# Start-up section before the first head: PE warm-up matmuls, and the order of the norm, rotary-angle and table work on ACT, Pool and DVE

A Trainium2 kernel in raw Bass, reviewed for correctness before it was run.

## The reference

~~~python
import math
import jax, jax.numpy as jnp
from jax import lax
import numpy as np
D_MODEL = 1024
BATCH = 1
SEQ = 1024
DEPTH = 1
DA_HEADS = 4
DA_HALF = 64
DA_VDIM = 2 * DA_HALF
DA_WIDTH = DA_HEADS * DA_VDIM
ROPE_THETA = 500000.0
ROPE_DIM = DA_HALF // 4
QBLK = 128
RET_HEADS = 4
RET_KDIM = 128
RET_VDIM = 128
RET_WIDTH = RET_HEADS * RET_VDIM
RET_THETA = 10000.0
RCHUNK = 128
SPLIT_SIZES = [DA_WIDTH, DA_WIDTH, DA_WIDTH,
               RET_HEADS * RET_KDIM, RET_HEADS * RET_KDIM, RET_WIDTH, RET_WIDTH,
               D_MODEL, D_MODEL]
IN_COLS = sum(SPLIT_SIZES)
N_GROUPS = 4
EXPERTS_PER_GROUP = 8
N_EXPERTS = N_GROUPS * EXPERTS_PER_GROUP
TOP_K = 2
EXPERT_FF = 512
MOE_BLOCK = 128
EPS = 1e-6
kernel_name = "hybrid_diffattn_retention_hiermoe"
def rms_norm(x, g):
    xf = x.astype(jnp.float32)
    y = xf * lax.rsqrt(jnp.mean(xf * xf, axis=-1, keepdims=True) + EPS)
    return (y * g.astype(jnp.float32)).astype(x.dtype)
def apply_rope(x, positions, rot_dim, theta):
    half = rot_dim // 2
    freqs = jnp.power(jnp.float32(theta), -2.0 * jnp.arange(half, dtype=jnp.float32) / rot_dim)
    ang = positions.astype(jnp.float32)[..., None] * freqs
    ang = ang.reshape(ang.shape[:2] + (1,) * (x.ndim - 3) + (half,))
    cos, sin = jnp.cos(ang), jnp.sin(ang)
    xf = x.astype(jnp.float32)
    x1, x2, rest = xf[..., :half], xf[..., half:rot_dim], xf[..., rot_dim:]
    out = jnp.concatenate([x1 * cos - x2 * sin, x2 * cos + x1 * sin, rest], axis=-1)
    return out.astype(x.dtype)
def diff_attention(q, k, v, lam):
    B, S, H, _, d = q.shape
    nb = S // QBLK
    scale = 1.0 / math.sqrt(d)
    qb = q.reshape(B, nb, QBLK, H, 2, d).transpose(1, 0, 2, 3, 4, 5)
    kpos = jnp.arange(S)
    def one_block(args):
        qblk, i = args
        s = jnp.einsum('bqhcd,bkhcd->bhcqk', qblk, k).astype(jnp.float32) * scale
        qpos = i * QBLK + jnp.arange(QBLK)
        mask = kpos[None, :] <= qpos[:, None]
        p = jax.nn.softmax(jnp.where(mask, s, -jnp.inf), axis=-1)
        a = p[:, :, 0] - lam * p[:, :, 1]
        return jnp.einsum('bhqk,bkhe->bqhe', a.astype(v.dtype), v)
    o = lax.map(one_block, (qb, jnp.arange(nb)))
    return o.transpose(1, 0, 2, 3, 4).reshape(B, S, H, v.shape[-1])
def retention(q, k, v):
    B, S, H, dk = q.shape
    dv = v.shape[-1]
    C = RCHUNK
    nc = S // C
    log_g = jnp.log1p(-jnp.exp2(-5.0 - jnp.arange(H, dtype=jnp.float32)))
    idx = jnp.arange(C, dtype=jnp.float32)
    rel = idx[:, None] - idx[None, :]
    dmask = jnp.where(rel[None] >= 0, jnp.exp(jnp.maximum(rel, 0.0)[None] * log_g[:, None, None]), 0.0)
    zeta = jnp.exp((C - 1 - idx)[None, :] * log_g[:, None])
    xi = jnp.exp((idx + 1.0)[None, :] * log_g[:, None])
    g_chunk = jnp.exp(C * log_g)
    qc = q.reshape(B, nc, C, H, dk)
    kc = k.reshape(B, nc, C, H, dk)
    vc = v.reshape(B, nc, C, H, dv)
    s = jnp.einsum('bnihd,bnjhd->bnhij', qc, kc) * dmask
    o_intra = jnp.einsum('bnhij,bnjhe->bnihe', s, vc)
    kv = jnp.einsum('bnjhd,hj,bnjhe->nbhde', kc, zeta, vc)
    def step(r, kv_n):
        return g_chunk[None, :, None, None] * r + kv_n, r
    _, r_prev = lax.scan(step, jnp.zeros((B, H, dk, dv), jnp.float32), kv)
    o_cross = jnp.einsum('bnihd,hi,nbhde->bnihe', qc, xi, r_prev)
    return (o_intra + o_cross).reshape(B, S, H, dv)
def hier_moe(h, w_gr, b_gr, w_er, b_er, w_gate, w_up, w_down):
    B, S, D = h.shape
    N = B * S
    hf = h.reshape(N, D)
    gl = (hf @ w_gr + b_gr).astype(jnp.float32)
    g_idx = jnp.argmax(gl, axis=-1)
    p_g = jnp.take_along_axis(jax.nn.softmax(gl, axis=-1), g_idx[:, None], axis=1)[:, 0]
    el = (hf @ w_er + b_er).astype(jnp.float32).reshape(N, N_GROUPS, EXPERTS_PER_GROUP)
    el_sel = jnp.take_along_axis(el, g_idx[:, None, None], axis=1)[:, 0]
    top_v, top_i = lax.top_k(el_sel, TOP_K)
    w = jax.nn.softmax(top_v, axis=-1) * p_g[:, None]
    e_flat = (g_idx[:, None] * EXPERTS_PER_GROUP + top_i).reshape(-1).astype(jnp.int32)
    w_flat = w.reshape(-1)
    NK = N * TOP_K
    order = jnp.argsort(e_flat)
    e_s = e_flat[order]
    t_s = (order // TOP_K).astype(jnp.int32)
    w_s = w_flat[order]
    counts = jnp.zeros((N_EXPERTS,), jnp.int32).at[e_flat].add(1)
    padded = ((counts + MOE_BLOCK - 1) // MOE_BLOCK) * MOE_BLOCK
    pad_end = jnp.cumsum(padded)
    pad_start = pad_end - padded
    start = jnp.cumsum(counts) - counts
    dest = pad_start[e_s] + jnp.arange(NK, dtype=jnp.int32) - start[e_s]
    P = NK + N_EXPERTS * MOE_BLOCK
    nblk = P // MOE_BLOCK
    row_tok = jnp.zeros((P,), jnp.int32).at[dest].set(t_s)
    row_w = jnp.zeros((P,), jnp.float32).at[dest].set(w_s)
    blk_expert = jnp.clip(jnp.searchsorted(pad_end, jnp.arange(nblk, dtype=jnp.int32) * MOE_BLOCK, side='right'),
                          0, N_EXPERTS - 1)
    xs = hf[row_tok].reshape(nblk, MOE_BLOCK, D)
    def expert_block(args):
        xb, eid = args
        a = xb @ w_gate[eid]
        u = xb @ w_up[eid]
        return (jax.nn.silu(a) * u) @ w_down[eid]
    ys = lax.map(expert_block, (xs, blk_expert)).reshape(P, D)
    out = jnp.zeros((N, D), h.dtype).at[row_tok].add(ys * row_w[:, None].astype(h.dtype))
    return out.reshape(B, S, D)
def setup_inputs(seed: int = 0) -> dict:
    key = jax.random.key(seed)
    ks = jax.random.split(key, 24)
    nrm = lambda k, shape, fan: jax.random.normal(k, shape, jnp.float32) * fan ** -0.5
    gain = lambda k, shape: 1.0 + 0.02 * jax.random.normal(k, shape, jnp.float32)
    L = DEPTH
    x = jax.random.normal(ks[0], (BATCH, SEQ, D_MODEL), jnp.float32)
    offsets = jax.random.randint(ks[1], (BATCH, 1), 0, 1024, jnp.int32)
    positions = (offsets + jnp.arange(SEQ, dtype=jnp.int32)[None, :]).astype(jnp.int32)
    return {
        "x": x,
        "positions": positions,
        "norm1_g": gain(ks[2], (L, D_MODEL)),
        "w_in": nrm(ks[3], (L, D_MODEL, IN_COLS), D_MODEL),
        "q_norm_g": gain(ks[4], (L, DA_HALF)),
        "k_norm_g": gain(ks[5], (L, DA_HALF)),
        "lambda_q1": 0.1 * jax.random.normal(ks[6], (L, DA_HALF), jnp.float32),
        "lambda_k1": 0.1 * jax.random.normal(ks[7], (L, DA_HALF), jnp.float32),
        "lambda_q2": 0.1 * jax.random.normal(ks[8], (L, DA_HALF), jnp.float32),
        "lambda_k2": 0.1 * jax.random.normal(ks[9], (L, DA_HALF), jnp.float32),
        "diff_subln_g": gain(ks[10], (L, DA_VDIM)),
        "ret_gn_g": gain(ks[11], (L, RET_WIDTH)),
        "ret_gn_b": 0.02 * jax.random.normal(ks[12], (L, RET_WIDTH), jnp.float32),
        "w_branch_a": nrm(ks[13], (L, DA_WIDTH, D_MODEL), DA_WIDTH),
        "w_branch_b": nrm(ks[14], (L, RET_WIDTH, D_MODEL), RET_WIDTH),
        "w_out": nrm(ks[15], (L, D_MODEL, D_MODEL), D_MODEL),
        "norm2_g": gain(ks[16], (L, D_MODEL)),
        "w_group_router": nrm(ks[17], (L, D_MODEL, N_GROUPS), D_MODEL),
        "b_group_router": 0.01 * jax.random.normal(ks[18], (L, N_GROUPS), jnp.float32),
        "w_expert_router": nrm(ks[19], (L, D_MODEL, N_EXPERTS), D_MODEL),
        "b_expert_router": 0.01 * jax.random.normal(ks[20], (L, N_EXPERTS), jnp.float32),
        "w_gate": nrm(ks[21], (L, N_EXPERTS, D_MODEL, EXPERT_FF), D_MODEL),
        "w_up": nrm(ks[22], (L, N_EXPERTS, D_MODEL, EXPERT_FF), D_MODEL),
        "w_down": nrm(ks[23], (L, N_EXPERTS, EXPERT_FF, D_MODEL), EXPERT_FF),
    }
def reference(x, positions, norm1_g, w_in, q_norm_g, k_norm_g, lambda_q1, lambda_k1, lambda_q2, lambda_k2,
              diff_subln_g, ret_gn_g, ret_gn_b, w_branch_a, w_branch_b, w_out, norm2_g,
              w_group_router, b_group_router, w_expert_router, b_expert_router, w_gate, w_up, w_down):
    B, S, D = x.shape
    split_idx = np.cumsum(SPLIT_SIZES)[:-1].tolist()
    for l in range(DEPTH):
        lam_init = 0.8 - 0.6 * math.exp(-0.3 * l)
        h = rms_norm(x, norm1_g[l])
        qa, ka, va, qb, kb, vb, gb, gate_a, gate_b = jnp.split(h @ w_in[l], split_idx, axis=-1)
        qa = apply_rope(rms_norm(qa.reshape(B, S, DA_HEADS, 2, DA_HALF), q_norm_g[l]), positions, ROPE_DIM, ROPE_THETA)
        ka = apply_rope(rms_norm(ka.reshape(B, S, DA_HEADS, 2, DA_HALF), k_norm_g[l]), positions, ROPE_DIM, ROPE_THETA)
        va = va.reshape(B, S, DA_HEADS, DA_VDIM)
        lam = (jnp.exp(jnp.sum(lambda_q1[l].astype(jnp.float32) * lambda_k1[l].astype(jnp.float32)))
               - jnp.exp(jnp.sum(lambda_q2[l].astype(jnp.float32) * lambda_k2[l].astype(jnp.float32)))
               + lam_init)
        oa = rms_norm(diff_attention(qa, ka, va, lam), diff_subln_g[l]) * (1.0 - lam_init)
        ya = oa.reshape(B, S, DA_WIDTH) @ w_branch_a[l]
        qr = apply_rope(qb.reshape(B, S, RET_HEADS, RET_KDIM), positions, RET_KDIM, RET_THETA).astype(jnp.float32)
        kr = apply_rope(kb.reshape(B, S, RET_HEADS, RET_KDIM), positions, RET_KDIM, RET_THETA).astype(jnp.float32) * RET_KDIM ** -0.5
        vr = vb.reshape(B, S, RET_HEADS, RET_VDIM).astype(jnp.float32)
        ob = retention(qr, kr, vr)
        mu = jnp.mean(ob, axis=-1, keepdims=True)
        var = jnp.mean(jnp.square(ob - mu), axis=-1, keepdims=True)
        ob = ((ob - mu) * lax.rsqrt(var + EPS)).reshape(B, S, RET_WIDTH)
        ob = (ob * ret_gn_g[l].astype(jnp.float32) + ret_gn_b[l].astype(jnp.float32)).astype(x.dtype)
        yb = (jax.nn.silu(gb) * ob) @ w_branch_b[l]
        merged = jax.nn.sigmoid(gate_a) * ya + jax.nn.sigmoid(gate_b) * yb
        x = x + merged @ w_out[l]
        h2 = rms_norm(x, norm2_g[l])
        x = x + hier_moe(h2, w_group_router[l], b_group_router[l], w_expert_router[l], b_expert_router[l],
                         w_gate[l], w_up[l], w_down[l])
    return x
_drawn_inputs = setup_inputs
def setup_inputs(seed=0):
    import zlib
    import numpy as np
    out = dict(_drawn_inputs(seed))
    spreads = {}
    factors = {'q_norm_g': 3.25,
     'k_norm_g': 2.864,
     'lambda_q1': 2.716,
     'lambda_k2': 7.36,
     'diff_subln_g': 9.941,
     'ret_gn_g': 15.885,
     'ret_gn_b': 15.703,
     'b_group_router': 12.827,
     'b_expert_router': 14.238,
     'norm2_g': 4.525}
    for name, (base, spread) in spreads.items():
        noise = np.random.default_rng([zlib.crc32(name.encode()), seed]).standard_normal(out[name].shape)
        drawn = base * np.exp(spread * noise) if base else spread * noise
        out[name] = __import__('jax').numpy.asarray(drawn.astype(out[name].dtype))
    for name, factor in factors.items():
        out[name] = (out[name] * factor).astype(out[name].dtype)
    return out
~~~

## The kernel before

This version passed the check below.

Parts that the change does not touch are left out, as marked.

~~~python
from contextlib import ExitStack
import math
import numpy as np
import concourse.bass as bass
from concourse import mybir
ALU = mybir.AluOpType
ACT = mybir.ActivationFunctionType
AX_X = mybir.AxisListType.X
F32 = mybir.dt.float32
F32R = mybir.dt.float32r
I32 = mybir.dt.int32
BF16 = mybir.dt.bfloat16
DS = bass.ds
P = 128
EPS = 1e-6
BIG_NEG = -1.0e30
QA, KA, VA, QB, KB, VB, GB, GATE_A, GATE_B = 0, 512, 1024, 1536, 2048, 2560, 3072, 3584, 4608
N_TILES = 8
N_KD = 8
N_HEADS = 4
N_EXP = 32
LAM_INIT = 0.8 - 0.6 * math.exp(-0.3 * 0)
BLOCK = 128
MAX_BLOCKS = 8
FREE = 1
N_UNITS = 16
DMA = 16
R_DIFFS, R_WEIGHTS = 82, 99
NO_ROW = 1024
N_SLOTS = 10
N_GROUPS = 4
# ... lines 32 to 37 left out
PIECES = sorted((use_of(e, c), e, c) for e in range(N_EXP) for c in range(6))
assert [q for q, _, _ in PIECES] == list(range(6 * N_EXP))
BLOCK_BITS = 7
GATE_PRODUCTS = [("P1", m) for m in range(8)] + [("P2", m) for m in range(8)]
# ... lines 42 to 44 left out
PLACE = {product: o for o, product in enumerate(GATE_PRODUCTS)}
N_GATE = len(GATE_PRODUCTS)
PLAIN = ("P1", "P2", "P4")
ONTO = ("P2", "P3", "P7")
SUM_NO = {"P5": 1, "P6": 2, "P3": 3, "P7": 4}
BANK_OF = (1, 3, 4, 5, 0, 2, 6, 7)
FILLED = 4
N_WC = 4
GATE_ADDS = 40
# ... lines 54 to 61 left out
N_RAW = 6
GATE_PIECES, PIECE_NO = [], {}
# ... lines 64 to 73 left out
RAW_OF, RAW_COUNT, RAW_BEFORE = [], [], []
# ... lines 75 to 87 left out
WC_LAND = (6, 9, *_early)
WC_FROM = (0, 0, *[_count[b] * 16 for b in _early])
WC_BEHIND = (0, 0, *[PLACE["P4", GATE_PIECES[_last[b]][1]] + 1 for b in _early])
LANDED = (*[_count[b] * 16 + (128 if b in _early else 0) for b in range(N_RAW)], 128, 16, 16, 128)
T1_SUM_AT = {11: 0, 14: 1, 15: 2, 16: 3}
MAGIC = 1.5 * 2.0 ** 23
TWO_PI = (6.28125, 0.001934051513671875, 1.2556659146e-6)
PI_BELOW = 3.1415925
CONST_WIDTHS = [
# ... lines 97 to 100 left out
CONST_AT = {}
# ... lines 102 to 105 left out
N_CONST = _at
LATE = CONST_AT["strict"][0]
# ... lines 108 to 111 left out
def constants():
# ... lines 113 to 119 left out
    c["iota"] = np.tile(np.arange(256.0), (P, 1))
    c["spread"] = np.tile(np.array([position_of(slot) for slot in range(P)], np.float64), (P, 1))
    fa = np.power(np.float32(500000.0), (-2.0 * np.arange(8, dtype=np.float32) / np.float32(16)).astype(np.float32))
    fr = np.power(np.float32(10000.0), (-2.0 * np.arange(64, dtype=np.float32) / np.float32(128)).astype(np.float32))
    c["freq"] = np.tile(np.concatenate([fa, fr]), (P, 1))
# ... lines 125 to 127 left out
    c["ret_g"] = np.tile(gamma ** P, (P, 1))
    c["ret_ginv"] = np.tile(gamma ** -P, (P, 1))
# ... lines 130 to 132 left out
    c["rev_grp"] = np.tile(-BIG_NEG * (4.0 - np.arange(4.0)), (P, 1))
# ... lines 134 to 139 left out
def decoder_layer(nc, T):
    with ExitStack() as ctx:
# ... lines 142 to 151 left out
        def psum(name, shape):
            return ctx.enter_context(nc.psum_tensor(name, shape, F32))
        def sem(name):
            return ctx.enter_context(nc.semaphore(name))
        KIB = 1024
# ... lines 157 to 174 left out
        R_HT, R_A, R_B, R_OT = place(64 * KIB), place(24 * KIB), place(32 * KIB), place(32 * KIB)
        R_WORK = cursor[0]
# ... lines 177 to 206 left out
        V = sb("V", [P, N_TILES, 128])
# ... lines 208 to 233 left out
        U = sb("U", [P, 2, 128])
# ... lines 235 to 359 left out
        PROJ = [psum("proj0", [P, 512]), psum("proj1", [P, 512])]
        SC = psum("scores", [P, 2, 1024])
        TB = psum("turned", [P, 512])
        OB = psum("outs", [P, 512])
        x2_dram = nc.dram_tensor("x2_rows", (1024, 1024), F32, kind="Internal").ap()
# ... lines 365 to 373 left out
        wu_v = T["w_up"][0].rearrange("e (p k) f -> e p (k f)", p=P)
        wd_v = T["w_down"][0].rearrange("e (p k) n -> e p (k n)", p=P)
        def bank(n):
            if n < 4:
                return SC[:, n // 2, (n % 2) * 512:(n % 2) * 512 + 512]
            return [PROJ[0], PROJ[1], TB, OB][n - 4][:, :]
        def x_bank(i, half):
            return bank(2 * half + (1 if i else 0))
        names = """pos_in first_turned x_next wA_first late_in g1_in consts_in gains_in small_in x_in0 x_in1 x_in2 x_in3 x_sq_done x_ms_done x_rstd_done
            xn_done xT_done hH_done hL_done lam_step ang_step trig_done
            tables_made
            wA_landed wA_high wA_low wB_landed wB_high wB_low gn_landed t_free projA projB sqA_done
            vA_done ssA_done msA_done rstdA_done gainA_done normA_done ropedA qkTA qkHA scored
            negged exped sums_used probs_done aT1 aT2 pv_done o_sq o_ms o_rstd oN_done
            oTA qkS_done vg_done tanh_done cosB sinB ropedB sg_done qkTB kv_done U_done
            st_done sT_done oB bn_step bn_r onR_done gate_step gated gTB gate_sums h_step h_high h_low
            wC_high wC_low oT_high oT_low c_done gate_out sig_mul merged_step
            wD_high wD_low mH mL d_done x2_done router_in wrg_done n2_sq n2_rstd x2T_done x2T_out lg_done logit_done masks_out
            route_step place_step before_done pos_mm rows_mm
            weight_exps x0_T x0_H x0_L tables_done w_land0 w_land1 w_land2 w_land3 w_land4 w_land5 w_land6 w_land7 w_land8 w_land9 w_used
            w_split w_lows idx_copied xe_landed0 xe_landed1 xe_landed2 xe_landed3 xeT_done xeH_done xeL_done silu_done hid_done hidT_done
            hidH_done hidL_done y_out scattered x2_stored out_stored again_landed0 again_landed1 xs_done first_sum first_norm cur_landed rows_weighed head_consts xe_zero v_w v_hi v_lo""".split()
        S = {n: sem(n) for n in names}
        block = ctx.enter_context(nc.Block())
        FILL, ROUND = range(0, 3), range(3, 19)
        SPLIT_AT = {10: 0, 12: 1, 13: 2, 14: 3, 17: 4, 18: 5}
        T1_HIGH_AT = {12: 0, 15: 1, 16: 2, 17: 3}
        PREP = {3: [0, 1], 4: [2], 5: [3, 4], 6: [5], 7: [6, 7],
                11: [0, 1], 12: [2, 3], 13: [4, 5], 14: [6], 15: [7]}
        def tile_at(s):
            if s < 0:
# ... lines 405 to 432 left out
        STARTS_FREE = """t_free ssA_done ropedB sg_done qkTA gated gTB U_done sT_done
            exped tanh_done onR_done pv_done projB qkS_done y_out""".split()
        @block.sync
        def _(sp):
# ... lines 437 to 452 left out
            sp.dma_start(subln_col, T["diff_subln_g"][0].rearrange("(p o) -> p o", o=1),
                         allow_slow_non_contiguous=True).then_inc(S["small_in"], DMA)
            for j, n in enumerate(("lambda_q1", "lambda_k1", "lambda_q2", "lambda_k2")):
                sp.dma_start(lam_rows[:, j, :], T[n][0].partition_broadcast(P)).then_inc(S["small_in"], DMA)
            sp.wait_ge(S["trig_done"], 3)
            sp.wait_ge(S["lam_step"], 4)
            def load_B(h, h8):
# ... lines 460 to 463 left out
                sp.wait_ge(S["xT_done"], 16)
                sp.wait_ge(S["gated"], h8 + FREE)
                for j, n in enumerate(("ret_gn_g", "ret_gn_b")):
                    sp.dma_start(gn_rows[:, j, :],
# ... lines 468 to 474 left out
            def load_gate(n):
                kind, m, name, _, _ = GATE_PIECES[n]
                if RAW_BEFORE[n] is not None:
# ... lines 478 to 480 left out
                    else:
                        sp.wait_ge(S["gate_sums"], 4 * m_before + SUM_NO[user])
                col, k = {"A11": (GATE_A, 0), "A12": (GATE_A, 4), "A21": (GATE_B, 0), "A22": (GATE_B, 4)}[name]
                sp.dma_start(gate_raw[RAW_OF[n]][:], w_in_v[:, k:k + 4, col + m * 128:col + m * 128 + 128]
# ... lines 485 to 495 left out
            def load_router():
# ... lines 497 to 500 left out
                sp.dma_start(g2_cols[:], T["norm2_g"][0].rearrange("(k p) -> p k", p=P),
                             allow_slow_non_contiguous=True).then_inc(S["router_in"], DMA)
                sp.dma_start(g2x, T["norm2_g"][0].rearrange("(p k) -> p k", k=8)).then_inc(S["router_in"], DMA)
            sp.wait_ge(S["projA"], 8 * N_HEADS)
# ... lines 505 to 582 left out
                                  (w_high[slot][:, lo:lo + 512], w_low[slot][:, lo:lo + 512]), kk == 0, kk == 3)
            return last
        T_FILL, T_ROUND = 3, 28 + 16
        @block.tensor
        def _(pe):
            pe.wait_ge(S["consts_in"], DMA)
            def turn_tile(i):
                pe.wait_ge(S["xn_done"], i + 1)
                if i >= 2:
                    pe.wait_ge(S["hL_done"], 2 * i)
                for half in range(2):
                    for k in range(4 * half, 4 * half + 4):
                        last = pe.transpose(x_bank(i, half)[:, k % 4 * 128:(k % 4 + 1) * 128],
                                            x_all[:, i, k * 128:(k + 1) * 128], ident)
                    last.then_inc(S["xT_done"], 1)
            pe.wait_ge(S["ang_step"], 1)
            pe.transpose(TB[:, 0:8], pos_rows_f[:], ident[0:8, 0:8]).then_inc(S["first_turned"], 1)
            pe.wait_ge(S["g1_in"], DMA + 1)
            for half, spare in enumerate((PROJ[1], OB)):
                pe.matmul(spare[:, :], ones_row[:], g1_one[:, half * 512:half * 512 + 512], start=True, stop=True
                          ).then_inc(S["first_turned"], 1)
            turn_tile(0)
            right = {"P1": b11, "P2": b21, "P3": b22}
            for kind, t in (("P5", "t1"), ("P6", "t2"), ("P7", "t3"), ("P4", "t4")):
                right[kind] = (h_high[t], h_low[t])
            def gate_part(o, k):
                (kind, m), slot = GATE_PRODUCTS[o], o % 4
                high, low_ = right[kind]
                added = kind in ONTO
                last = split3(pe, bank(bank_no(kind, m)), (gate_high[slot][:, k, :], gate_low[slot][:, k, :]),
                              (high[:, k, :], low_[:, k, :]), k == 0 and not added, k == 3, added)
                if k == 3:
                    last.then_inc(S["c_done"], 1)
            first_pieces = [(o, k) for o in range(FILLED) for k in range(4)]
            def first_gates(n):
                for o, k in first_pieces[:n]:
                    if k == 0:
                        pe.wait_ge(S["wC_low"], o + 1)
# ... lines 621 to 623 left out
                del first_pieces[:n]
            def head_steps(h, steps, more=True):
                h8, h7, hT, h24 = times(pe, h, 8), times(pe, h, 7), times(pe, h, T_ROUND), times(pe, h, 24)
                t_used = [0 if steps[0] < 3 else T_FILL]
# ... lines 628 to 658 left out
                for s in steps:
                    (u0, _, _), (u1, i1, n1), (u2, i2, n2), (u3, i3, n3) = tiles_of(s, more)
                    if u1 == "A":
                        pe.wait_ge(S["normA_done"], h8 + (n1 + 1))
                        take_turned()
                        pe.transpose(TB[:, 0:128], qkA[:, 0:128], ident)
                        pe.transpose(TB[:, 128:256], qkA[:, 128:256], ident).then_inc(S["qkTA"], 1)
                    if u1 == "B":
                        pe.wait_ge(S["ropedB"], h8 * 2 + (2 * n1 + 2) + FREE)
                        take_turned()
                        pe.transpose(TB[:, 0:128], qkR[:, 0:2, :].rearrange("p a b -> p (a b)"), ident)
                        pe.transpose(TB[:, 128:256], qkR[:, 2:4, :].rearrange("p a b -> p (a b)"), ident).then_inc(S["qkTB"], 1)
                    project(s, [6, 7])
                    if h == 0 and s == 5:
                        pe.wait_ge(S["hL_done"], 16)
                    if u1 == "A":
                        if i1 == 0:
                            pe.wait_ge(S["sT_done"], h8 + n1 + FREE)
                            pe.wait_ge(S["U_done"], h7 + 7 * (n1 // 8) + FREE)
                        pe.wait_ge(S["exped"], h8 * 2 + 2 * n1 + FREE)
# ... lines 679 to 692 left out
                    if u1 == "B":
                        if i1 == 0:
                            pe.wait_ge(S["exped"], h8 * 2 + 16 + FREE)
                        pe.wait_ge(S["sT_done"], h8 + n1 + FREE)
                        turned_free()
                        pe.matmul(bank(0)[:, 0:128], qkT[:, i1 % 2, 128:256], qkT[:, i1 % 2, 0:128],
                                  start=True, stop=True).then_inc(S["st_done"], 1)
                    if u2 == "B" and i2 == 0:
                        project(s + 1, [0])
                    if u2 == "B":
                        pe.wait_ge(S["sT_done"], h8 + (n2 + 1) + FREE)
                        if i2 == 0:
                            pe.wait_ge(S["oN_done"], h8 + 8)
                        else:
                            pe.wait_ge(S["onR_done"], h8 + n2 + FREE)
                            pe.wait_ge(S["U_done"], h7 + n2 + FREE)
                        last = pe.matmul(OB[:, 0:128], sT[:, i2 % 2, :], vg[:, i2 % 2, 0:128], start=True, stop=(i2 == 0))
                        if i2 > 0:
                            last = pe.matmul(OB[:, 0:128], qkT[:, i2 % 2, 0:128], U[:, i2 % 2, :], start=False, stop=True)
                        last.then_inc(S["oB"], 1)
                    if u1 == "B" and i1 < N_TILES - 1:
                        pe.wait_ge(S["U_done"], h7 + n1 + FREE)
# ... lines 715 to 989 left out
        def _(act):
# ... lines 991 to 1007 left out
            def high_half(t, u):
                ks = slice(2 * u, 2 * u + 2)
                act.wait_ge(S["h_step"], {"t3": 12 + 3 * u + 3, "t2": 18 + 2 * u + 2, "t4": 22 + 2 * u + 2}[t])
                if t == "t4":
                    act.wait_ge(S["c_done"], PLACE["P2", 7] + 1)
                act.activation(h_high[t][:, ks, :], h_raw[t][:, ks, :], ACT.Copy).then_inc(S["h_high"], 1)
            def high_C(s):
                act.wait_ge(S[f"w_land{WC_LAND[s % N_WC]}"], WC_FROM[s % N_WC] + (s // N_WC + 1) * 2 * DMA)
# ... lines 1016 to 1019 left out
            def head_steps(h, steps, more=True):
                h8, h48, h64 = times(act, h, 8), times(act, h, 48), times(act, h, 64)
                for s in steps:
# ... lines 1023 to 1039 left out
                    if h == 0 and s == 0:
                        act.activation(stats[:, 20:21], const("half_pi"), ACT.Exp).then_inc(S["trig_done"], 1)
                    if h == 0 and s < 5:
                        square_tile(s + 3)
                    if u0 == "B":
# ... lines 1045 to 1049 left out
                        if i0 >= 2:
                            act.wait_ge(S["oB"], h8 + (n0 - 1))
                            act.wait_ge(S["sg_done"], h8 + (n0 - 1) + FREE)
                        if i0 >= 4:
                            act.wait_ge(S["gated"], h8 + (n0 - 3) + FREE)
                        act.activation(qkS[:, 0:2, :], src_bank[:, 0:128].rearrange("p (a b) -> p a b", a=2), ACT.Copy,
                                       scale=head_c[:, 0:1]).then_inc(S["qkS_done"], 1)
# ... lines 1057 to 1089 left out
                    if u3 == "B" and (more or i3 < N_TILES - 1):
                        act.wait_ge(S["gTB"], h8 + (n3 + 1) + FREE)
                        act.activation(oT[:, h + 4, i3 * 128:(i3 + 1) * 128], TB[:, 0:128], ACT.Copy, scale=0.25
                                       ).then_inc(S["t_free"], 1)
                    if u1 == "A":
                        L = (i1 + 1) * 128
# ... lines 1096 to 1102 left out
                    if h == 0 and s <= 4:
                        high_tile(s + 2 if s < 4 else 7)
            act.dma_start(g1_one[:], T["norm1_g"][0:1]).then_inc(S["g1_in"], DMA)
            act.dma_start(pos_rows[:], T["positions"][0].rearrange("(i p) -> i p", p=P)).then_inc(S["pos_in"], DMA)
            for j, n in enumerate(("q_norm_g", "k_norm_g")):
                act.dma_start(gains[:, j, :], T[n][0].partition_broadcast(P)).then_inc(S["gains_in"], DMA)
            def square_tile(i):
                act.wait_ge(S["x_next" if i == 1 else f"x_in{i // 2}"], DMA)
                if i:
                    act.wait_ge(S["x_sq_done"], i)
                act.activation(x_sq[:], x_all[:, i, :], ACT.Square, accum_out=x_ss[:, i:i + 1]).then_inc(S["x_sq_done"], 1)
            def high_tile(i):
                for half in range(2):
                    act.wait_ge(S["xT_done"], 2 * i + half + 1)
                    act.activation(hTH[i // 4][:, 4 * half:4 * half + 4, i % 4 * 128:(i % 4 + 1) * 128],
                                   x_bank(i, half).rearrange("p (k c) -> p k c", k=4), ACT.Copy).then_inc(S["hH_done"], 1)
            act.wait_ge(S["consts_in"], DMA)
            act.activation(lam_e[:, 0:1], const("half_pi"), ACT.Sin).then_inc(S["trig_done"], 1)
            for half, spare in enumerate((PROJ[1], OB)):
                if half == 1:
                    square_tile(0)
                act.wait_ge(S["first_turned"], 2 + half)
                act.activation(g1_row[:, half * 512:half * 512 + 512], spare[:, :], ACT.Copy).then_inc(S["g1_in"], 1)
            high_tile(0)
            for k in range(8):
                if k == 2:
                    act.wait_ge(S["ang_step"], 9)
                    act.activation(sin_t[:], ang[:], ACT.Sin).then_inc(S["trig_done"], 1)
                    act.activation(cos_t[:], turns[:], ACT.Sin, scale=-1.0, bias=const("half_pi")).then_inc(S["trig_done"], 1)
                if k == 4:
                    square_tile(1)
                high(wAH[:, k, :], wA_in[:, k, :], S["wA_first" if k < 4 else "wA_landed"], 3 * DMA, S["wA_high"])
            high_tile(1)
            square_tile(2)
            head_steps(0, FILL)
            for h in range(N_HEADS - 1):
                head_steps(h, ROUND)
            head_steps(N_HEADS - 1, ROUND, more=False)
            def copy_product(m):
                act.wait_ge(S["c_done"], PLACE["P1", m] + 1)
                act.activation(gateB[1][:, m, :], bank(bank_no("P1", m)), ACT.Copy).then_inc(S["gate_out"], 1)
            high_operand(6)
            high_operand(7)
            act.wait_ge(S["gTB"], 8 * N_HEADS + FREE)
            act.activation(oT[:, N_HEADS + 3, 7 * 128:8 * 128], TB[:, 0:128], ACT.Copy, scale=0.25).then_inc(S["t_free"], 1)
            for m in range(4):
# ... lines 1149 to 1294 left out
            def block_steps(n, e, b):
                act.wait_ge(S["v_w"], n * (6 * DMA) + 6 * DMA)
                for c in range(6):
                    act.activation(w_high[c][:], w_in6[c][:], ACT.Copy).then_inc(S["v_hi"], 1)
                x_high(n + (N_EXP + 1))
                act.wait_ge(S["w_used"], n * 6 + (6 * N_EXP + 4))
                act.activation(silu[:], PROJ[0][:, :], ACT.Silu, scale=cur_r[:, 0:1]).then_inc(S["silu_done"], 1)
                hid_high(n + (N_EXP + 1))
                act.wait_ge(S["w_used"], n * 6 + (6 * N_EXP + 6))
                act.activation(y[:], SC[:, 1, :], ACT.Copy, scale=cur_w[:, 0:1]).then_inc(S["y_out"], 1)
            act.wait_ge(S["scattered"], DMA * N_EXP)
            overflow(act, block_steps)
        @block.gpsimd
        def _(pool):
            mhalf = const("minus_half")
            pool.memset(ones_row[:], 1.0).then_inc(S["g1_in"], 1)
            pool.wait_ge(S["consts_in"], DMA)
            def x_powers(tiles):
                for i in tiles:
                    pool.wait_ge(S["x_ms_done"], i + 1)
                    pool.tensor_tensor(x_rstd[:, i:i + 1], x_ms[:, i:i + 1], mhalf[:, 0:1], ALU.pow).then_inc(S["x_rstd_done"], 1)
            pool.tensor_copy(identB[:], ident).then_inc(S["tables_made"], 1)
            pool.tensor_copy(causalB[:], const("causal")).then_inc(S["tables_made"], 1)
            x_powers(range(2))
            pool.wait_ge(S["trig_done"], 3)
            pool.wait_ge(S["gains_in"], 2 * DMA)
            pool.tensor_scalar(gains[:, 0, :], gains[:, 0, :], 0.125, None, ALU.mult).then_inc(S["tables_made"], 1)
            pool.wait_ge(S["tables_made"], 3)
            pool.tensor_scalar(rope_sin[:, 0:2, 0, :], gains[:, :, 8:16], -1.0, None, ALU.mult).then_inc(S["tables_made"], 1)
            pool.wait_ge(S["tables_made"], 4)
            for a in range(2):
                pool.tensor_tensor(gain_cos[:, :, a, 0:16].rearrange("p t (u d) -> p t u d", u=2),
                                   cos_t[:, :, 0:8].unsqueeze(2).to_broadcast([P, N_TILES, 2, 8]),
                                   gains[:, a, 0:16].rearrange("p (u d) -> p u d", u=2).unsqueeze(1).to_broadcast([P, N_TILES, 2, 8]),
                                   ALU.mult).then_inc(S["tables_made"], 1)
                pool.tensor_copy(gain_cos[:, :, a, 16:64], gains[:, a, 16:64].unsqueeze(1).to_broadcast([P, N_TILES, 48])
                                 ).then_inc(S["tables_made"], 1)
                if a == 1:
                    x_powers([2])
                for u in range(2):
                    pool.tensor_tensor(gain_sin[:, :, a, 8 * u:8 * u + 8], sin_t[:, :, 0:8],
                                       (gains[:, a, 0:8] if u else rope_sin[:, a, 0, :]).unsqueeze(1).to_broadcast([P, N_TILES, 8]),
                                       ALU.mult).then_inc(S["tables_made"], 1)
            def head_steps(h, steps, more=True):
                h8 = times(pool, h, 8)
                for s in steps:
                    (u0, i0, n0), (u1, i1, n1), (u2, i2, n2), (u3, i3, n3) = tiles_of(s, more)
                    if s == 3:
                        pool.wait_ge(S["qkS_done"], h8 * 2 + FREE)
                        pool.wait_ge(S["sT_done"], h8 + FREE)
                        lo = CONST_AT["ret_q"][0]
                        pool.tensor_copy(head_c[:], consts[:, lo:lo + 16].rearrange("p (a b) -> p b a", b=4)[:, DS(h, 1), :]
# ... lines 1347 to 1353 left out
                    if u3 == "B":
                        if i3 == 0:
                            pool.wait_ge(S["gn_landed"], h * 32 + 32)
                        pool.wait_ge(S["onR_done"], h8 + (n3 + 1) + FREE)
                        pool.tensor_tensor(onR[:], onR[:], gn_rows[:, 0, :], ALU.mult).then_inc(S["gate_step"], 1)
                        pool.wait_ge(S["gate_step"], h8 * 2 + (2 * n3 + 1))
                        pool.tensor_tensor(onR[:], onR[:], gn_rows[:, 1, :], ALU.add).then_inc(S["gate_step"], 1)
                        pool.wait_ge(S["gate_step"], h8 * 2 + (2 * n3 + 2))
                        pool.wait_ge(S["gTB"], h8 + n3 + FREE)
                        pool.wait_ge(S["sg_done"], h8 + (n3 + 1) + FREE)
                        pool.tensor_tensor(gatedR[:], onR[:], sg[:, i3 % 4, :], ALU.mult).then_inc(S["gated"], 1)
                    if u0 == "A":
                        pool.wait_ge(S["ssA_done"], h8 + (n0 + 1) + FREE)
# ... lines 1367 to 1377 left out
                    if u2 == "B":
                        pool.wait_ge(S["bn_step"], h * 24 + (3 * n2 + 3))
                        pool.tensor_tensor(bstat[:, 9:10], bstat[:, 8:9], mhalf[:, 0:1], ALU.pow).then_inc(S["bn_r"], 1)
            head_steps(0, FILL)
            for h in range(N_HEADS - 1):
# ... lines 1383 to 1461 left out
        def _(dve):
# ... lines 1463 to 1488 left out
            def head_steps(h, steps, more=True):
# ... lines 1490 to 1497 left out
                for s in steps:
# ... lines 1499 to 1509 left out
                    if u2 == "A":
                        L = (i2 + 1) * 128
# ... lines 1512 to 1520 left out
                    if u1 == "A":
                        L = (i1 + 1) * 128
                        dve.wait_ge(S["scored"], h8 + (n1 + 1))
                        dve.tensor_reduce(negmax, SC[:, :, 0:L], AX_X, ALU.max, negate=True).then_inc(S["negged"], 1)
                    if u1 == "B":
                        dve.wait_ge(S["st_done"], h8 + (n1 + 1))
                        dve.scalar_tensor_tensor(sT[:, i1 % 2, :], bank(0)[:, 0:128], head_c[:, 3:4], const("tri"), ALU.mult, ALU.mult
                                                 ).then_inc(S["sT_done"], 1)
                    if u0 == "B":
                        cos = cos_t[:, i0, 8:72].unsqueeze(1).to_broadcast([P, 4, 64])
                        dve.wait_ge(S["qkS_done"], h8 * 2 + (2 * n0 + 2) + FREE)
                        dve.tensor_tensor(qkCos[:], qkS[:], cos, ALU.mult).then_inc(S["cosB"], 1)
                    if u2 == "B":
                        dve.wait_ge(S["oB"], h8 + (n2 + 1))
                        dve.bn_stats(bstat[:, 0:6], OB[:, 0:128]).then_inc(S["bn_step"], 1)
                        dve.wait_ge(S["bn_step"], h24 + (3 * n2 + 1))
                        dve.bn_aggr(bstat[:, 6:8], bstat[:, 0:6]).then_inc(S["bn_step"], 1)
                        dve.wait_ge(S["bn_step"], h24 + (3 * n2 + 2))
                        dve.tensor_scalar(bstat[:, 8:9], bstat[:, 7:8], EPS, None, ALU.add).then_inc(S["bn_step"], 1)
                    if u1 == "B" and i1 < N_TILES - 1:
                        dve.wait_ge(S["kv_done"], h7 + (n1 + 1))
# ... lines 1542 to 1582 left out
                    if u2 == "B":
                        dve.wait_ge(S["bn_r"], h8 + (n2 + 1))
                        dve.wait_ge(S["gated"], h8 + n2 + FREE)
                        dve.tensor_scalar(onR[:], OB[:, 0:128], bstat[:, 6:7], bstat[:, 9:10], ALU.subtract, ALU.mult
                                          ).then_inc(S["onR_done"], 1)
                    if u0 == "B":
                        dve.wait_ge(S["tanh_done"], h8 + (n0 + 1) + FREE)
# ... lines 1590 to 1606 left out
                        dve.wait_ge(S["sums_used"], h24 + (3 * n1 + 1))
                        dve.scalar_tensor_tensor(map2_scale, rowsum[:, 0:1], lam, map2_inv, ALU.mult, ALU.mult
                                                 ).then_inc(S["sums_used"], 1)
                    if h == 0 and s < 4:
                        low_tile(s + 2)
                    if h == 0 and s == 3:
                        norm_tile(6)
                    if h == 0 and s == 4:
                        low_tile(7)
            def mean_tile(i):
                dve.wait_ge(S["x_sq_done"], i + 1)
                dve.tensor_scalar(x_ms[:, i:i + 1], x_ss[:, i:i + 1], 1.0 / 1024, EPS, ALU.mult, ALU.add
                                  ).then_inc(S["x_ms_done"], 1)
            def norm_tile(i):
                if i == 0:
                    dve.wait_ge(S["g1_in"], DMA + 3)
                dve.wait_ge(S["x_rstd_done"], i + 1)
                dve.scalar_tensor_tensor(x_all[:, i, :], x_all[:, i, :], x_rstd[:, i:i + 1], g1_row[:], ALU.mult, ALU.mult
                                         ).then_inc(S["xn_done"], 1)
            def low_tile(i):
                for half in range(2):
                    dve.wait_ge(S["hH_done"], 2 * i + half + 1)
                    cols = slice(i % 4 * 128, (i % 4 + 1) * 128)
                    dve.tensor_tensor(hTL[i // 4][:, 4 * half:4 * half + 4, cols], x_bank(i, half).rearrange("p (k c) -> p k c", k=4),
                                      hTH[i // 4][:, 4 * half:4 * half + 4, cols].bitcast(F32), ALU.subtract).then_inc(S["hL_done"], 1)
            count = [0]
            def angle(ins):
                count[0] += 1
                ins.then_inc(S["ang_step"], 1)
                dve.wait_ge(S["ang_step"], count[0])
            def lam_sums():
# ... lines 1638 to 1645 left out
            dve.wait_ge(S["pos_in"], DMA)
            angle(dve.tensor_copy(pos_rows_f[:], pos_rows[:]))
            dve.wait_ge(S["consts_in"], DMA)
            dve.wait_ge(S["first_turned"], 1)
            angle(dve.tensor_tensor(ang[:], TB[:, 0:8].unsqueeze(2).to_broadcast([P, 8, 72]),
                                    const("freq").unsqueeze(1).to_broadcast([P, 8, 72]), ALU.mult))
            angle(dve.tensor_scalar(turns[:], ang[:], 1.0 / (2 * math.pi), MAGIC, ALU.mult, ALU.add))
            angle(dve.tensor_scalar(turns[:], turns[:], -MAGIC, None, ALU.add))
            for n, part in enumerate(TWO_PI):
                angle(dve.scalar_tensor_tensor(ang[:], turns[:], -part, ang[:], ALU.mult, ALU.add))
                if n == 0:
                    mean_tile(0)
                if n == 1:
                    norm_tile(0)
            angle(dve.tensor_scalar(ang[:], ang[:], PI_BELOW, -PI_BELOW, ALU.min, ALU.max))
            angle(dve.scalar_tensor_tensor(turns[:], ang[:], -1.0, ang[:], ALU.mult, ALU.max))
            low_tile(0)
            for k in range(8):
                if k == 4:
                    mean_tile(1)
                if k == 5:
                    norm_tile(1)
                low(wAL[:, k, :], wA_in[:, k, :], wAH[:, k, :], S["wA_high"], k + 1, S["wA_low"])
            low_tile(1)
            mean_tile(2)
            norm_tile(2)
            head_steps(0, FILL)
            for h in range(N_HEADS - 1):
                head_steps(h, ROUND)
            head_steps(N_HEADS - 1, ROUND, more=False)
            def sum_t3(u):
                ks = slice(2 * u, 2 * u + 2)
                t = h_raw["t3"][:, ks, :]
                dve.wait_ge(S["projB"], 8 * N_HEADS + FREE)
                dve.tensor_tensor(t, b22[0][:, ks, :].bitcast(F32), b12[0][:, ks, :].bitcast(F32), ALU.subtract).then_inc(S["h_step"], 1)
                dve.wait_ge(S["h_step"], 12 + 3 * u + 1)
                dve.tensor_tensor(t, t, b22[1][:, ks, :].bitcast(F32), ALU.add).then_inc(S["h_step"], 1)
                dve.wait_ge(S["h_step"], 12 + 3 * u + 2)
                dve.tensor_tensor(t, t, b12[1][:, ks, :].bitcast(F32), ALU.subtract).then_inc(S["h_step"], 1)
            def sum_t2(u):
                ks = slice(2 * u, 2 * u + 2)
                t = h_raw["t2"][:, ks, :]
                dve.wait_ge(S["c_done"], PLACE["P1", 7] + 1)
                dve.wait_ge(S["h_step"], 12)
                dve.tensor_tensor(t, b22[0][:, ks, :].bitcast(F32), h_raw["t1"][:, ks, :], ALU.subtract).then_inc(S["h_step"], 1)
                dve.wait_ge(S["h_step"], 18 + 2 * u + 1)
                dve.tensor_tensor(t, t, b22[1][:, ks, :].bitcast(F32), ALU.add).then_inc(S["h_step"], 1)
            def sum_t4(u):
                ks = slice(2 * u, 2 * u + 2)
                t = h_raw["t4"][:, ks, :]
                dve.wait_ge(S["h_step"], 18 + 2 * u + 2)
                dve.tensor_tensor(t, h_raw["t2"][:, ks, :], b21[0][:, ks, :].bitcast(F32), ALU.subtract).then_inc(S["h_step"], 1)
                dve.wait_ge(S["h_step"], 22 + 2 * u + 1)
                dve.tensor_tensor(t, t, b21[1][:, ks, :].bitcast(F32), ALU.subtract).then_inc(S["h_step"], 1)
            def low_half(t, u):
                ks = slice(2 * u, 2 * u + 2)
                dve.wait_ge(S["h_high"], {"t1": 2 * u + 2, "t3": 5 + u, "t2": 7 + u, "t4": 9 + u}[t])
                dve.tensor_tensor(h_low[t][:, ks, :], h_raw[t][:, ks, :], h_high[t][:, ks, :].bitcast(F32), ALU.subtract
                                  ).then_inc(S["h_low"], 1)
            def operand_sum(o):
                (kind, m), slot = GATE_PRODUCTS[o], o % 4
# ... lines 1707 to 1710 left out
                if kind == "P5":
                    dve.tensor_tensor(gate_sum[slot][:], gate_raw[RAW_OF[a21]][:], gate_raw[RAW_OF[a22]][:], ALU.add
                                      ).then_inc(S["gate_sums"], 1)
                elif kind == "P6":
                    dve.wait_ge(S["gate_sums"], 4 * m + 1)
                    dve.tensor_tensor(gate_sum[slot][:], gate_sum[(o - 1) % 4][:], gate_raw[RAW_OF[a11]][:], ALU.subtract
                                      ).then_inc(S["gate_sums"], 1)
                elif kind == "P3":
                    dve.wait_ge(S["gate_sums"], 4 * m + 2)
                    dve.tensor_tensor(gate_sum[slot][:], gate_raw[RAW_OF[a12]][:], gate_sum[(o - 1) % 4][:], ALU.subtract
                                      ).then_inc(S["gate_sums"], 1)
                else:
                    dve.tensor_tensor(gate_sum[slot][:], gate_raw[RAW_OF[a11]][:], gate_raw[RAW_OF[a21]][:], ALU.subtract
                                      ).then_inc(S["gate_sums"], 1)
            def add_products(o):
                kind, m = GATE_PRODUCTS[o]
# ... lines 1727 to 2016 left out
_INS = ["x", "positions", "norm1_g", "w_in", "q_norm_g", "k_norm_g", "lambda_q1", "lambda_k1", "lambda_q2", "lambda_k2",
        "diff_subln_g", "ret_gn_g", "ret_gn_b", "w_branch_a", "w_branch_b", "w_out", "norm2_g",
        "w_group_router", "b_group_router", "w_expert_router", "b_expert_router", "w_gate", "w_up", "w_down"]
def kernel(**inputs):
# ... lines 2021 to 2027 left out
    for full, a in arrays.items():
        tensors[full[3:]] = nc.dram_tensor(full, a.shape, mybir.dt.from_np(a.dtype), kind="ExternalInput").ap()
    tensors["out"] = nc.dram_tensor("out_0", (1, 1024, 1024), F32, kind="ExternalOutput").ap()
# ... lines 2031 to 2034 left out
~~~

## The change

The change keeps TensorE busy during the start-up phase, so that its clock gate is released before the real projections begin. It does this with small matmuls whose results are thrown away, written into a score bank that is not yet in use. The memset of the ones row gets its own semaphore, so PE can start on it before the gain row lands. The first square is pulled ahead of the gain-row copies, and the sin and cos work is deferred behind the first weight halves, so that tiles 0 and 1 are normalised sooner.

~~~diff
--- before.py
+++ after.py
@@ -385,9 +385,9 @@
             wA_landed wA_high wA_low wB_landed wB_high wB_low gn_landed t_free projA projB sqA_done
             vA_done ssA_done msA_done rstdA_done gainA_done normA_done ropedA qkTA qkHA scored
             negged exped sums_used probs_done aT1 aT2 pv_done o_sq o_ms o_rstd oN_done
             oTA qkS_done vg_done tanh_done cosB sinB ropedB sg_done qkTB kv_done U_done
-            st_done sT_done oB bn_step bn_r onR_done gate_step gated gTB gate_sums h_step h_high h_low
+            st_done sT_done oB bn_step bn_r onR_done gate_step gated gTB gate_sums h_step h_high h_low ones_made
             wC_high wC_low oT_high oT_low c_done gate_out sig_mul merged_step
             wD_high wD_low mH mL d_done x2_done router_in wrg_done n2_sq n2_rstd x2T_done x2T_out lg_done logit_done masks_out
             route_step place_step before_done pos_mm rows_mm
             weight_exps x0_T x0_H x0_L tables_done w_land0 w_land1 w_land2 w_land3 w_land4 w_land5 w_land6 w_land7 w_land8 w_land9 w_used
@@ -594,15 +594,22 @@
                     for k in range(4 * half, 4 * half + 4):
                         last = pe.transpose(x_bank(i, half)[:, k % 4 * 128:(k % 4 + 1) * 128],
                                             x_all[:, i, k * 128:(k + 1) * 128], ident)
                     last.then_inc(S["xT_done"], 1)
+            def stay_awake(n, one, many):
+                for _ in range(n):
+                    pe.matmul(bank(3)[:, 0:128], one, many, start=True, stop=True)
+            pe.wait_ge(S["ones_made"], 1)
+            stay_awake(6, ones_row[:], ones_row[:])
             pe.wait_ge(S["ang_step"], 1)
             pe.transpose(TB[:, 0:8], pos_rows_f[:], ident[0:8, 0:8]).then_inc(S["first_turned"], 1)
-            pe.wait_ge(S["g1_in"], DMA + 1)
+            pe.wait_ge(S["g1_in"], DMA)
             for half, spare in enumerate((PROJ[1], OB)):
                 pe.matmul(spare[:, :], ones_row[:], g1_one[:, half * 512:half * 512 + 512], start=True, stop=True
                           ).then_inc(S["first_turned"], 1)
+            stay_awake(8, ident, ident)
             turn_tile(0)
+            stay_awake(6, ident, ident)
             right = {"P1": b11, "P2": b21, "P3": b22}
             for kind, t in (("P5", "t1"), ("P6", "t2"), ("P7", "t3"), ("P4", "t4")):
                 right[kind] = (h_high[t], h_low[t])
             def gate_part(o, k):
@@ -1117,21 +1124,19 @@
                     act.activation(hTH[i // 4][:, 4 * half:4 * half + 4, i % 4 * 128:(i % 4 + 1) * 128],
                                    x_bank(i, half).rearrange("p (k c) -> p k c", k=4), ACT.Copy).then_inc(S["hH_done"], 1)
             act.wait_ge(S["consts_in"], DMA)
             act.activation(lam_e[:, 0:1], const("half_pi"), ACT.Sin).then_inc(S["trig_done"], 1)
+            square_tile(0)
             for half, spare in enumerate((PROJ[1], OB)):
-                if half == 1:
-                    square_tile(0)
                 act.wait_ge(S["first_turned"], 2 + half)
                 act.activation(g1_row[:, half * 512:half * 512 + 512], spare[:, :], ACT.Copy).then_inc(S["g1_in"], 1)
             high_tile(0)
             for k in range(8):
-                if k == 2:
+                if k == 4:
+                    square_tile(1)
                     act.wait_ge(S["ang_step"], 9)
                     act.activation(sin_t[:], ang[:], ACT.Sin).then_inc(S["trig_done"], 1)
                     act.activation(cos_t[:], turns[:], ACT.Sin, scale=-1.0, bias=const("half_pi")).then_inc(S["trig_done"], 1)
-                if k == 4:
-                    square_tile(1)
                 high(wAH[:, k, :], wA_in[:, k, :], S["wA_first" if k < 4 else "wA_landed"], 3 * DMA, S["wA_high"])
             high_tile(1)
             square_tile(2)
             head_steps(0, FILL)
@@ -1306,23 +1311,24 @@
             overflow(act, block_steps)
         @block.gpsimd
         def _(pool):
             mhalf = const("minus_half")
-            pool.memset(ones_row[:], 1.0).then_inc(S["g1_in"], 1)
+            pool.memset(ones_row[:], 1.0).then_inc(S["ones_made"], 1)
             pool.wait_ge(S["consts_in"], DMA)
             def x_powers(tiles):
                 for i in tiles:
                     pool.wait_ge(S["x_ms_done"], i + 1)
                     pool.tensor_tensor(x_rstd[:, i:i + 1], x_ms[:, i:i + 1], mhalf[:, 0:1], ALU.pow).then_inc(S["x_rstd_done"], 1)
             pool.tensor_copy(identB[:], ident).then_inc(S["tables_made"], 1)
             pool.tensor_copy(causalB[:], const("causal")).then_inc(S["tables_made"], 1)
-            x_powers(range(2))
-            pool.wait_ge(S["trig_done"], 3)
+            x_powers([0])
             pool.wait_ge(S["gains_in"], 2 * DMA)
             pool.tensor_scalar(gains[:, 0, :], gains[:, 0, :], 0.125, None, ALU.mult).then_inc(S["tables_made"], 1)
             pool.wait_ge(S["tables_made"], 3)
             pool.tensor_scalar(rope_sin[:, 0:2, 0, :], gains[:, :, 8:16], -1.0, None, ALU.mult).then_inc(S["tables_made"], 1)
             pool.wait_ge(S["tables_made"], 4)
+            x_powers([1])
+            pool.wait_ge(S["trig_done"], 3)
             for a in range(2):
                 pool.tensor_tensor(gain_cos[:, :, a, 0:16].rearrange("p t (u d) -> p t u d", u=2),
                                    cos_t[:, :, 0:8].unsqueeze(2).to_broadcast([P, N_TILES, 2, 8]),
                                    gains[:, a, 0:16].rearrange("p (u d) -> p u d", u=2).unsqueeze(1).to_broadcast([P, N_TILES, 2, 8]),
@@ -1618,9 +1624,9 @@
                 dve.tensor_scalar(x_ms[:, i:i + 1], x_ss[:, i:i + 1], 1.0 / 1024, EPS, ALU.mult, ALU.add
                                   ).then_inc(S["x_ms_done"], 1)
             def norm_tile(i):
                 if i == 0:
-                    dve.wait_ge(S["g1_in"], DMA + 3)
+                    dve.wait_ge(S["g1_in"], DMA + 2)
                 dve.wait_ge(S["x_rstd_done"], i + 1)
                 dve.scalar_tensor_tensor(x_all[:, i, :], x_all[:, i, :], x_rstd[:, i:i + 1], g1_row[:], ALU.mult, ALU.mult
                                          ).then_inc(S["xn_done"], 1)
             def low_tile(i):
@@ -1657,14 +1663,15 @@
                     mean_tile(0)
                 if n == 1:
                     norm_tile(0)
             angle(dve.tensor_scalar(ang[:], ang[:], PI_BELOW, -PI_BELOW, ALU.min, ALU.max))
-            angle(dve.scalar_tensor_tensor(turns[:], ang[:], -1.0, ang[:], ALU.mult, ALU.max))
             low_tile(0)
             for k in range(8):
+                if k == 2:
+                    angle(dve.scalar_tensor_tensor(turns[:], ang[:], -1.0, ang[:], ALU.mult, ALU.max))
+                if k == 3:
+                    mean_tile(1)
                 if k == 4:
-                    mean_tile(1)
-                if k == 5:
                     norm_tile(1)
                 low(wAL[:, k, :], wA_in[:, k, :], wAH[:, k, :], S["wA_high"], k + 1, S["wA_low"])
             low_tile(1)
             mean_tile(2)
~~~

## The check

The check is the build for the chip, then a run in the instruction-level simulator with its race detector on. The run must end, and the outputs must be finite and agree with the reference within bounds. The ways it can end:

A. it passes
B. a data race: two accesses to the same memory (SBUF, PSUM or DRAM) that nothing orders, a PSUM bank conflict among them
C. a semaphore race: a wait that different increments can meet, or an increment or clear that is not ordered with a wait and can change what the wait sees
D. deadlock or hang: instructions wait on each other for ever, whether the build finds the cycle, the simulator stops, or the run times out
E. NaN or inf turns up in an output or on the way
F. wrong values: finite, but they differ from the reference by more than the check allows
G. a read of memory that was never written or still holds another tile's data, or an access out of bounds
H. the build refuses the kernel: no space, an operand or instruction that the hardware rules do not allow, or a check of the builder such as low-precision accumulation
I. the chip stops the program with an error

## The review, before the run

**Scratch bank of the warm-up matmuls.** `stay_awake` writes `bank(3)[:, 0:128]`, which is `SC[:, 1, 512:640]`. Tile 0 uses `x_bank(0, half)`, banks 0 and 2. While the warm-up runs, ACT reads PROJ[1], OB and banks 0 and 2. DVE reads TB and banks 0 and 2. No other engine touches bank 3 in that window, so there is no bank conflict.

The next user is `turn_tile(1)`, half 1, on PE itself. ACT reads that bank only after `xT_done >= 4`, raised by the last transpose of that half.

**Same-engine overwrite.** Twenty matmuls write the same bytes with no semaphore between them, then the transposes overwrite them. The Trainium skill's PSUM page says matmuls start and complete in program order. The kernel already relies on this: `split3` accumulates into one region unsynchronised, and four transposes share one increment. Each warm-up matmul has `start=True`. Transposes of later tiles already overwrite banks 1 and 3 with bits set, so stale written-bits do no harm. This is the least trusted place in the visible code, because ACT does wait on itself before reusing `x_sq`.

**Shapes and initialisation.** `ones_row` must be [1,128], since it produces a 128-partition output against `g1_one`. Ones by ones therefore gives [128,128]. `ident` is covered by the `consts_in` wait that opens PE, and `ones_row` by `ones_made >= 1`. All values are finite and none is read.

**`g1_in`.** It now receives 16 from the DMA and 2 from ACT, 18 in total. PE waits for 16. ACT's two increments follow `first_turned` 2 and 3, which PE raises after that wait, so only the DMA can satisfy it. DVE waits for `DMA + 2` = 18, the exact total. The new semaphore brings the list to about 156.

**`ang_step`.** The calls number 1 copy, 1 product, 2 rounding, 3 reductions, 1 clamp and 1 absolute value, which makes 9. The ninth now sits at DVE `k == 2`, after `low_tile(0)` and lows 0 and 1. Those need `hH_done` 2 and `wA_high` 2, and ACT supplies both before its `k == 4` wait on 9. There is no cycle.

**Tile 1 chain.**
- ACT issues highs 0 to 3, then `square_tile(1)`, giving `x_sq_done` = 2.
- DVE `mean_tile(1)` at `k == 3` needs only that, and raises `x_ms_done` to 2.
- Pool `x_powers([1])` comes after `gains_in` and its own `tables_made` 3 and 4, and none of these depends on tile 1.
- DVE `norm_tile(1)` at `k == 4` then sees `x_rstd_done` 2.
- Pool's later `trig_done >= 3` is met by ACT after `ang_step` 9.

`x_next` must not sit behind SP's `trig_done` wait. The x loads do not appear on the ACT or Pool queues shown. On SP, `load_B` after that wait already needs all 16 `xT_done`. They therefore belong in the part before it.

**Tile 0 chain.** `square_tile(0)` now needs only `x_in0`. The in-place `norm_tile(0)` is still ordered behind it through `x_sq_done`, `x_ms_done` and `x_rstd_done`.

**Moved Pool work.** The `gains` scaling and the `rope_sin` write now precede `trig_done` 3. The `tables_made` counts are unchanged. `gain_cos` and `gain_sin`, which read `cos_t` and `sin_t`, stay behind the wait. The remaining doubt is an overlay not shown: `rope_sin` over `ang` or `turns`, or `x_sq` over the position rows. SP's explicit `trig_done` and `lam_step` waits before `load_B` suggest that the angle scratch is overlaid by later loads instead.

**Angle operands while in flight.** ACT reads `ang` and `turns` after step 9. DVE writes neither afterwards, and SP waits for `trig_done` 3.

**Numerics.** The same operations run on the same operands, so values do not change.

Chances: A 87, B 5, C 1, D 3, E 0.5, F 1, G 1, H 1, I 0.5.

Forecast: A

## The result

The version passed the check. It also gave the right result on a Trainium2 chip.

## Which parts matter

Each of these was run through the same check:

- the change without its part at lines 598 to 605 (from `pe.wait_ge(S["ang_step"], 1)`) of the kernel before: deadlocked ("DeadlockException: Deadlock detected! / simulate(): machine quiescent with 49 timeline(s) still parked — deadlock: /   core 0 I-1044: parked on DeviceAcquire { device: Engine { engine: PE, component: WAIT_STAGE }, role: OTHER, parts: DeviceParts { mask: 65535, mode: 0 } }")
- the change without its part at lines 1132 to 1310 (from `if k == 4:`) of the kernel before: deadlocked ("DeadlockException: Deadlock detected! / simulate(): machine quiescent with 57 timeline(s) still parked — deadlock: /   core 0 I-1042: parked on DeviceAcquire { device: Engine { engine: PE, component: WAIT_STAGE }, role: OTHER, parts: DeviceParts { mask: 65535, mode: 0 } }")
- the change without its part at lines 1318 to 1325 (from `x_powers(range(2))`) of the kernel before: passed the check

## Why

**The split of the ones-row signal.** In the old kernel the Pool memset raised `g1_in`, so PE waited for `DMA + 1` = 17 and DVE for `DMA + 3` = 19. The memset now raises `ones_made`, which leaves `g1_in` with 16 from the DMA and 2 from ACT. PE waits for 16 and DVE's `norm_tile(0)` for 18.

ACT cannot fill in for the DMA at PE's wait. Its copies stand behind `act.wait_ge(S["first_turned"], 2 + half)`, and PE raises those counts only after that wait. The 18 is the exact total, so both copies and the DMA must be done.

Two runs show how tightly the ends are tied.

- **Without the PE part**, PE keeps `pe.wait_ge(S["g1_in"], DMA + 1)`. That wait stands before the two gain-row matmuls that raise `first_turned` to 2 and 3. ACT's wait on `first_turned` stands before the copies that raise `g1_in`. The count stays at 16, PE waits for ACT and ACT for PE, and the run deadlocked.
- **Without the part at 1132 to 1310**, the memset still raises `g1_in`, and nothing raises `ones_made`. PE's `pe.wait_ge(S["ones_made"], 1)` stands before all its matmuls and can never be met. This run also left the old `if k == 4:` with its `square_tile(1)` in place beside the new one. PE's wait alone explains the deadlock, so the run says nothing about the second square.

The tool lines name only PE's wait stage. The semaphores are read from the code.

Leaving DVE at `DMA + 3` would ask for 19 where only 18 arrive, and `norm_tile(0)` would never start (not run).

**The moved ninth angle step.** ACT waits for `ang_step` 9 at its `k == 4`, after four `wA_high` increments. DVE raises the ninth at its `k == 2`, after `low_tile(0)` and lows 0 and 1, which need `hH_done` 2 and `wA_high` 2. At `k == 5` it would sit behind low 4, which needs `wA_high` 5. ACT gives that only after its own wait, so the two would lock (not run).

**Tile 1.** ACT's `square_tile(1)` stands before that wait. DVE's `mean_tile(1)` at `k == 3` precedes `norm_tile(1)` at `k == 4`. Pool's `x_powers([1])` needs `x_ms_done` 2, and stands behind Pool's `gains_in` wait and its own earlier steps, none of which depends on tile 1. With the Pool part left out, both powers of `x_powers(range(2))` again come before the gain scaling, which goes back behind the `trig_done` wait, and the run passed. That reorder is therefore not needed to pass the check.

**Pool tables.** Only the gain scaling and `rope_sin` moved ahead of `trig_done` 3. The readers of `cos_t` and `sin_t` stayed behind it.

**Scratch bank.** Twenty matmuls write `bank(3)[:, 0:128]`. Until `turn_tile(1)` only PE touches that bank: tile 0 uses banks 0 and 2. ACT reads bank 3 after `xT_done` 4. Each warm-up matmul carries `start=True` and nothing reads its result. A scratch in bank 0 or 2 would put the last six matmuls on a bank that ACT is reading for tile 0, with no wait between them (not run).

**Not settled.** No run left out the warm-up matmuls alone, the `norm_tile(0)` count alone or the DVE reorder alone. The SP load order and the memory overlays in the omitted lines cannot be read here; only the runs that passed speak for them. No timing is shown, so the gain is unknown.

## On a chip

The chip run gave the right result, but neither result shows a time. Whether twenty small matmuls open the clock gate is open: the Trainium skill's page on TensorE says the activity window is about 3.4 µs and free-running, so the effect can vary from run to run. That successive PE writes to one bank land in issue order rests on the skill's PSUM page.

## The review in hindsight

The forecast of a pass was right. The deciding step was the recount of `g1_in`: 16 from the DMA and 2 from ACT, PE waiting for 16, DVE for 18, with ACT's increments placed behind PE's wait. The two deadlocked runs confirm that PE's wait on `g1_in` and the new `ones_made` signal have to change together.

The `ang_step` trace was also sound, since it compared the `wA_high` count DVE needs before the ninth step with the count ACT gives before waiting.

The doubts kept open were an overlay of `rope_sin` or `x_sq` and the same-engine overwrite in bank 3. The full pass with the race detector found no fault in either. The place named as least trusted, the overwrite in bank 3, was not varied by itself in any run; both deadlocked runs broke the `g1_in` and `ones_made` hand-over between PE, ACT and Pool. The review did check that hand-over, but did not rank it as the riskiest.

## What to carry to other kernels

When an increment moves from a shared semaphore to a new one, recount every wait on the old one and find the producer of every wait on the new one. Here, leaving either side of that move unmade deadlocked the kernel. When a step moves later in one engine's loop, compare what it now stands behind with what the waiting engine has issued before its own wait. When a run shows that an old order can be put back without failing, that run gives no correctness reason for the new order: ask for a timing, and still trace the waits of whichever order is kept.
